# A change to a kernel

A Trainium2 kernel in raw Bass. Each change is traced through the code before it is run; then its result is given, and at the end why.

## The inputs

From the reference program:

~~~python
D_MODEL = 1024
BATCH = 1
SEQ = 1024
DEPTH = 1
CHUNK = 64
QUERY_BLOCK = 128
FOX_HEAD_DIM = 64
N_FOX_HEADS = (D_MODEL // 2) // FOX_HEAD_DIM
D_FOX = N_FOX_HEADS * FOX_HEAD_DIM
GDN_HEAD_DIM = 128
N_GDN_HEADS = (D_MODEL // 2) // GDN_HEAD_DIM
D_GDN = N_GDN_HEADS * GDN_HEAD_DIM
D_MIX = D_FOX + D_GDN
CONV_K = 4
D_FF = 4 * D_MODEL
EPS = 1e-6
PROJ_SIZES = (D_FOX, D_FOX, D_FOX, N_FOX_HEADS, D_GDN, D_GDN, D_GDN, N_GDN_HEADS, N_GDN_HEADS, D_GDN)
D_PROJ = sum(PROJ_SIZES)
kernel_name = "fox_gdn_hymba_sandwich_block"
_drawn_inputs = setup_inputs
def setup_inputs(seed: int = 0) -> dict:
    key = jax.random.key(seed)
    ks = jax.random.split(key, 16)
    f32 = jnp.float32
    def gain(k, n):
        return 1.0 + 0.1 * jax.random.normal(k, (n,), f32)
    x = jax.random.normal(ks[0], (BATCH, SEQ, D_MODEL), f32)
    pre_mix_norm = gain(ks[1], D_MODEL)
    w_in = jax.random.normal(ks[2], (D_MODEL, D_PROJ), f32) * D_MODEL ** -0.5
    fox_f_bias = 3.0 + 0.5 * jax.random.normal(ks[3], (N_FOX_HEADS,), f32)
    fox_out_norm = gain(ks[4], FOX_HEAD_DIM)
    gdn_conv_w = jax.random.normal(ks[5], (CONV_K, 3 * D_GDN), f32) * CONV_K ** -0.5
    gdn_a_log = jnp.log(jax.random.uniform(ks[6], (N_GDN_HEADS,), f32, 1.0, 16.0))
    dt = jnp.exp(jax.random.uniform(ks[7], (N_GDN_HEADS,), f32, np.log(1e-3), np.log(1e-1)))
    gdn_dt_bias = dt + jnp.log(-jnp.expm1(-dt))
    gdn_out_norm = gain(ks[8], GDN_HEAD_DIM)
    w_out = jax.random.normal(ks[9], (D_MIX, D_MODEL), f32) * D_MIX ** -0.5
    post_mix_norm = gain(ks[10], D_MODEL)
    pre_mlp_norm = gain(ks[11], D_MODEL)
    w_up = jax.random.normal(ks[12], (D_MODEL, D_FF), f32) * D_MODEL ** -0.5
    w_down = jax.random.normal(ks[13], (D_FF, D_MODEL), f32) * D_FF ** -0.5
    post_mlp_norm = gain(ks[14], D_MODEL)
    return {"x": x, "pre_mix_norm": pre_mix_norm, "w_in": w_in, "fox_f_bias": fox_f_bias,
            "fox_out_norm": fox_out_norm, "gdn_conv_w": gdn_conv_w, "gdn_a_log": gdn_a_log,
            "gdn_dt_bias": gdn_dt_bias, "gdn_out_norm": gdn_out_norm, "w_out": w_out,
            "post_mix_norm": post_mix_norm, "pre_mlp_norm": pre_mlp_norm, "w_up": w_up,
            "w_down": w_down, "post_mlp_norm": post_mlp_norm}
def setup_inputs(seed=0):
    import zlib
    import numpy as np
    out = dict(_drawn_inputs(seed))
    spreads = {}
    factors = {}
    for name, (base, spread) in spreads.items():
        noise = np.random.default_rng([zlib.crc32(name.encode()), seed]).standard_normal(out[name].shape)
        drawn = base * np.exp(spread * noise) if base else spread * noise
        out[name] = __import__('jax').numpy.asarray(drawn.astype(out[name].dtype))
    for name, factor in factors.items():
        out[name] = (out[name] * factor).astype(out[name].dtype)
    return out
~~~

## The kernel

This version passes the check below. Parts that the changes do not touch are left out, as marked.

~~~python
from contextlib import ExitStack
import concourse.bass as bass
from concourse import mybir
F32 = mybir.dt.float32
F32R = mybir.dt.float32r
BF16 = mybir.dt.bfloat16
ALU = mybir.AluOpType
ACT = mybir.ActivationFunctionType
AX_X = mybir.AxisListType.X
P = 128
SEQ = 1024
D = 1024
KT = D // P
NT = SEQ // P
HALF = SEQ // 2
D_FF = 4 * D
FT = D_FF // P
CHUNK = 64
NCHUNK = SEQ // CHUNK
FOX_HEADS, FOX_DIM = 8, 64
# ... lines 21 to 23 left out
TAPS = 4
EPS = 1e-6
# ... lines 26 to 36 left out
CQ, CK, CV, CZ = range(4)
ROW_CUM, ROW_BETA, ROW_G, ROW_REST = 0, 32, 64, 96
BETA, MINUS_G, G_EXP, G_REST = range(4)
# ... lines 40 to 55 left out
PREP_UNITS = [(0, 10), (0, 11), (0, 12), (0, 13), (1, 0), (1, 1), (1, 2), (1, 3)]
SCAN_UNITS = [4, 5, 6, 7, 8, 9]
# ... lines 58 to 64 left out
        for _ in range(count):
# ... lines 66 to 93 left out
def numbered(names):
    return {name: n + 1 for n, name in enumerate(names)}
FILLS = [s for s in PREP_FILLS if s[0] not in ("gl", "decay")]
FILL = numbered(FILLS)
# ... lines 98 to 111 left out
    elif _w in ACT_READS:
        _act.append(_s)
    elif _w in DVE_READS:
# ... lines 115 to 155 left out
def build(nc, x, pre_mix_norm, w_in, fox_f_bias, fox_out_norm, gdn_conv_w, gdn_a_log,
# ... lines 157 to 163 left out
    with ExitStack() as ctx:
        def sem(name):
            return ctx.enter_context(nc.semaphore(name))
# ... lines 167 to 169 left out
        def banks(first, count=1):
            return ps[:, first * 512:(first + count) * 512]
# ... lines 172 to 177 left out
        big_hi = big.enter_context(nc.sbuf_tensor("big_hi", [P, KT, SEQ], F32R, side="right"))
# ... lines 179 to 330 left out
        TAIL_HALF = NT + NT // 2
# ... lines 332 to 336 left out
        def bank(f):
# ... lines 338 to 345 left out
        def placed(name, at, shape, dt=F32):
            return nc.alloc_sbuf_tensor_at(name, shape, dt, offset=at)
        HT = NT // 2
        HK = KT // 2
        FP = FT // 2
        act_dram = nc.dram_tensor("act_dram", (8, FP, P, HALF), F32, kind="Internal").ap()
        xn_dram = nc.dram_tensor("xn_dram", (SEQ, D), F32, kind="Internal").ap()
# ... lines 353 to 359 left out
        x_t = [placed(f"x_t{s}", 118912 + 4096 * s, [P, D]) for s in range(2)]
        y_buf = [placed(f"y_buf{s}", 127104 + 4096 * s, [P, D]) for s in range(2)]
        post_mix_row = placed("post_mix_row", 135296, [P, D])
        pre_mlp_row = placed("pre_mlp_row", 139392, [P, D])
        halves = placed("halves", 143488, [P, 2])
# ... lines 365 to 370 stand in the diff
        bt_raw = {6: h_raw[:, 0:HK, :], 7: h_t3[:, :, :], 5: h_t1[:, :, :], 4: h_raw[:, HK:KT, :], 3: h_b22[:, :, :]}
        w_top = w_raw
# ... lines 373 to 381 left out
        c22 = [placed(f"c22_{s}", 94336 + 2048 * s, [P, HALF]) for s in range(2)]
        c21 = [placed(f"c21_{s}", 98432 + 2048 * s, [P, HALF]) for s in range(2)]
# ... lines 384 to 390 stand in the diff
        db_lo = [placed(f"db_lo{s}", at + 6144, [P, HALF], F32R) for s, at in enumerate(D_AT)]
        wd = {(0, 0): placed("wd11", 45184, [P, FP, HALF]), (1, 0): placed("wd21", 147424, [P, FP, HALF]),
# ... lines 393 to 401 stand in the diff
        late_loaded = sem("late_loaded")
        x_late_loaded = [sem(f"x_late_loaded{s}") for s in range(2)]
# ... lines 404 to 408 left out
        o_square = sem("o_square")
        o_mean = sem("o_mean")
        o_power = sem("o_power")
# ... lines 412 to 427 left out
        up_done = sem("up_done")
        p1_copied = sem("p1_copied")
        c11_relu = sem("c11_relu")
        c11_ready = sem("c11_ready")
        c_step = sem("c_step")
        act_sums = sem("act_sums")
        act_stored = [sem(f"act_stored{s}") for s in range(2)]
        a_loaded = [sem(f"a_loaded{s}") for s in range(4)]
        wd_loaded = [sem(f"wd_loaded{s}") for s in range(8)]
        t_ready = sem("t_ready")
        d_hi_ready = sem("d_hi_ready")
        d_lo_ready = sem("d_lo_ready")
        d_done = sem("d_done")
# ... lines 441 to 447 stand in the diff
        SLOT_LOADS = [loads_before(GDN_HEADS, KT - 2) + NT // 2, loads_before(GDN_HEADS, KT - 1) + NT // 2]
        W_OUT_SPLIT = gemm_block(GDN_HEADS, KT)
        def head_loop_over(eng):
            eng.wait_ge(stored, 32 + 32 * GDN_HEADS)
        def mixed_banks(t):
            return banks(6, 2) if t == 1 else fox_s
        def out_banks(t):
            return banks(2 * (t % 2), 2)
        NPRE = 3
        BEFORE = [(0, 1), (1, 1), (0, 2), (1, 2), (2, 1), (2, 2)]
        UP_ORDER = list(BEFORE)
        SPLIT_ORDER = list(BEFORE)
        def up_turns(f):
            return (6, 7, 5, 4, 3) if f < NPRE else (1, 6, 7, 5, 2, 4, 3)
        for f in range(FP):
            SPLIT_ORDER += [(f, i) for i in up_turns(f)]
            UP_ORDER += [(f, i) for i in ((1, 6, 2, 7, 5, 4, 3) if f == FP - 1 else up_turns(f))]
        UP, SPLIT = numbered(UP_ORDER), numbered(SPLIT_ORDER)
# ... lines 466 to 474 left out
        def splits_after(f, i):
            if f + 1 == FP:
                return ()
            count, target = SPLIT[(0, 3)], 0
            for g in range(f + 1):
                for j in up_turns(g):
                    count = max(count, target)
                    target = SPLIT[(g + 1, j)] if (g + 1, j) not in BEFORE else 0
                    if (g, j) == (f, i):
                        return SPLIT_ORDER[count:max(count, target)]
        S_ORDER = (5, 6, 7, 3)
# ... lines 486 to 494 left out
        def c_count(f, what):
            return 8 * f + C_ORDER.index(what) + 1
# ... lines 497 to 499 left out
        BT = numbered(BT_ORDER)
        BT_COLS = (slice(0, 3 * P), slice(3 * P, 4 * P))
        def up_weights(f, i):
# ... lines 503 to 510 left out
            return s_w[:, S_ORDER.index(i), :, :]
        def wait_up_weights(eng, f, i):
            if i in (1, 2):
                first = (f, i) in BEFORE
                eng.wait_ge(top_loaded[top_slot(f, first)], 16 * top_count(f, first))
            elif i == 4:
# ... lines 517 to 542 stand in the diff
            sp.dma_start(x_in[0][:, :], x[0:P, :]).then_inc(x_loaded[0], 16)
            sp.dma_start(pre_row[:, :], pre_mix_norm.rearrange("(a d) -> a d", a=1).to_broadcast([P, D])).then_inc(pre_row_loaded, 16)
# ... lines 545 to 673 left out
            def store_act(f, i):
# ... lines 675 to 677 left out
                elif i == 2:
                    sp.wait_ge(c_step, c_count(f, "c21r"))
                elif i == 1:
                    sp.wait_ge(c11_ready, f + 1)
                else:
                    tile = s_act[i]
                    sp.wait_ge(act_sums, 4 * f + (7, 5, 6, 3).index(i) + 1)
                sp.dma_start(act_dram[i, f, :, :], tile[:, :]).then_inc(act_stored[f % 2], 16)
# ... lines 686 to 690 left out
            def load_a(n):
                p, kf = divmod(n, FP)
                if n >= 4:
                    sp.wait_ge(d_lo_ready, 2 * (n - 4) + 2)
                if p == 0:
# ... lines 696 to 709 stand in the diff
                sp.dma_start(wd[quadrant][:, kf, :], w_down[(FP * r + kf) * P:(FP * r + kf + 1) * P, c * HALF:(c + 1) * HALF]).then_inc(wd_loaded[j % 8], 16)
            sp.wait_ge(u_lo_ready, SPLIT[(FP - 1, 4)])
            sp.wait_ge(s_ready, 4 * FP)
            for n in range(4):
                load_a(n)
            sp.wait_ge(up_done, UP[(FP - 1, 2)])
            for j in range(WD_AHEAD):
# ... lines 717 to 742 stand in the diff
        def _(act):
            def unit(u, jn):
# ... lines 745 to 747 left out
                src = gemm_ps[:, act_out]
                if b == NB - 1:
                    act.wait_ge(gemm_done, g * 2 + n + 1)
                    for hh in range(2):
                        hr = head_rows(hh)
                        nc.scalar.activation(k_split[hh][hr, act_out], src[hr, :], ACT.Copy).then_inc(k_hi_ready, 1)
# ... lines 754 to 756 left out
                if b in CONV_BLOCKS:
                    idx = 2 * CONV_BLOCKS.index(b) + n
# ... lines 759 to 765 left out
                else:
                    act.wait_ge(gemm_done, g * 2 + n + 1)
                    dst = {0: v_fox[:, act_out], 1: c_raw[:, CZ, act_out], 5: q_fox[:, act_out]}[b]
# ... lines 769 to 1050 left out
            for f in range(FP):
                for i in up_turns(f):
                    if i == 1:
                        p1_out(f)
                    elif i == 2:
                        c11_out(f)
# ... lines 1057 to 1063 stand in the diff
                    act.wait_ge(u_lo_ready, SPLIT[(FP - 1, 4)])
# ... lines 1065 to 1105 stand in the diff
                g = gemm_block(jn, b)
                dve.wait_ge(w_hi_ready, g + 1)
                dve.wait_ge(w_lo_ready, g)
                nc.vector.tensor_tensor(w_lo[slot_of(b)][:, :, :], w_raw[slot_of(b)][:, :, :], w_hi[slot_of(b)][:, :, :].bitcast(F32),
                                        ALU.subtract).then_inc(w_lo_ready, 1)
            def head_taps_copy(jn):
                src = conv_all[:, :].rearrange("p (t k h) -> p t k h", t=TAPS, k=3)[:, :, :, bass.ds(jn, 1)]
                nc.vector.tensor_copy(taps[:, :, :], src.rearrange("p t k h -> p t (k h)")).then_inc(head_taps, 1)
            def unit(u, jn, first_tap=0, last_tap=TAPS - 1):
                b, n = u // 2, u % 2
                if b == NB - 1:
                    cols = slice(n * HALF, (n + 1) * HALF)
                    for hh in range(2):
                        hr, other = head_rows(hh), head_rows(1 - hh)
                        dve.wait_ge(k_hi_ready, (jn * 4 + 2 * n) + hh + 1)
                        step = nc.vector.tensor_tensor(k_split[hh][other, cols], gemm_ps[hr, cols], k_split[hh][hr, cols].bitcast(F32), ALU.subtract)
# ... lines 1122 to 1127 left out
                dst = c_raw[:, kind, n * HALF:(n + 1) * HALF]
# ... lines 1129 to 1137 left out
            def x_lo_part(t):
                dve.wait_ge(x_hi, t + 1)
                cols = slice(t * P, (t + 1) * P)
# ... lines 1141 to 1343 left out
            def t3_part(t):
                cols = slice((t - HT) * P, (t - HT + 1) * P)
# ... lines 1346 to 1366 left out
            def up_lo(f, i):
                r = ring_of(f, i)
                dve.wait_ge(u_hi_ready, SPLIT[(f, i)])
                nc.vector.tensor_tensor(ring_lo[r][:, :, :], up_weights(f, i), ring_hi[r][:, :, :].bitcast(F32), ALU.subtract).then_inc(u_lo_ready, 1)
            def bt_lo_part(i, part):
                cols = BT_COLS[part]
                dve.wait_ge(bt_hi_ready, BT[(i, part)])
                nc.vector.tensor_tensor(bt_lo[i][:, :, cols], bt_raw[i][:, :, cols], bt_hi[i][:, :, cols].bitcast(F32), ALU.subtract).then_inc(bt_lo_ready, 1)
# ... lines 1375 to 1388 left out
            up_lo(0, 1)
            t1_part(NT - 2)
            out_mean(NT - 1, 0)
            up_lo(1, 1)
# ... lines 1393 to 1395 left out
            up_lo(0, 2)
            out_mean(NT - 1, 1)
            up_lo(1, 2)
# ... lines 1399 to 1414 stand in the diff
            def relu_square(f, what, tile):
                dve.wait_ge(c_step, c_count(f, what) - 1)
                nc.vector.scalar_tensor_tensor(out=tile[:, :], in0=tile[:, :], scalar=0.0, in1=tile[:, :], op0=ALU.max, op1=ALU.mult).then_inc(c_step, 1)
            def c_out(f, i):
                dve.wait_ge(up_done, UP[(f, i)])
                if i == 6:
                    dve.wait_ge(p1_copied, f + 1)
                    psum_add(f, "u2", "b", p1_buf[f % 3][:, :], u2_buf[:, :])
                elif i == 7:
                    dve.wait_ge(c_step, c_count(f, "u2"))
                    psum_add(f, "u3", "c", u2_buf[:, :], u3_buf[:, :])
                elif i == 5:
                    if f >= 2:
                        dve.wait_ge(act_sums, 4 * (f - 2) + 4)
                        dve.wait_ge(act_stored[f % 2], 112 * (f // 2))
                    dve.wait_ge(c_step, c_count(f, "u3"))
                    psum_add(f, "c22", "d", u3_buf[:, :], c22[f % 2][:, :])
                    relu_square(f, "c22r", c22[f % 2])
                elif i == 4:
                    psum_add(f, "c21", "c", u2_buf[:, :], c21[f % 2][:, :])
                    relu_square(f, "c21r", c21[f % 2])
# ... lines 1436 to 1500 stand in the diff
            nc.gpsimd.memset(row_bias[:, :], 0.0).then_inc(params_cleared, 1)
# ... lines 1502 to 1585 left out
            def power(n):
                col = (n // 2 + NT * (n % 2)) if n < 2 * NT else n
                pool.wait_ge(o_mean, n + 1)
                nc.gpsimd.tensor_tensor(o_rs[:, col:col + 1], o_ms[:, col:col + 1], halves[:, 0:1], ALU.pow).then_inc(o_power, 1)
            def t24_part(t):
                cols = slice((t - HT) * P, (t - HT + 1) * P)
# ... lines 1592 to 1596 left out
            def s_part(f, i):
                top, bot = w_top[f % 2], w_bot[f % 2]
                a11, a12, a21, a22 = top[:, 0:HK, :], top[:, HK:KT, :], bot[:, 0:HK, :], bot[:, HK:KT, :]
                dst = s_w[:, S_ORDER.index(i), :, :]
# ... lines 1601 to 1614 left out
            def act_sum_part(f):
# ... lines 1616 to 1623 left out
                nc.gpsimd.tensor_tensor(s_act[6][:, :], s_act[5][:, :], a11, ALU.subtract).then_inc(act_sums, 1)
                pool.wait_ge(act_sums, 4 * f + 3)
                nc.gpsimd.tensor_tensor(s_act[3][:, :], a12, s_act[6][:, :], ALU.subtract).then_inc(act_sums, 1)
            for t in range(NT):
                power(2 * t)
                if t > HT:
                    t24_part(t - 1)
                power(2 * t + 1)
# ... lines 1632 to 1639 left out
            for f in range(FP):
                if f + 2 < FP:
# ... lines 1642 to 1682 stand in the diff
                rhs_hi = big_hi[:, k, n * HALF:(n + 1) * HALF]
                rhs_lo = big_lo[:, k, n * HALF:(n + 1) * HALF]
                acc = banks(n)
                nc.tensor.matmul(acc, w_hi[s][:, k, :], rhs_hi, start=(k == 0), stop=False)
                nc.tensor.matmul(acc, w_hi[s][:, k, :], rhs_lo, start=False, stop=False)
                last = nc.tensor.matmul(acc, w_lo[s][:, k, :], rhs_hi, start=False, stop=(k == KT - 1))
                if k == KT - 1:
                    last.then_inc(gemm_done, 1)
# ... lines 1691 to 1708 left out
            for t in range(NT):
# ... lines 1710 to 1712 left out
                for k in range(KT):
                    last = nc.tensor.transpose(banks(2 + 2 * (t % 2), 2)[:, k * P:(k + 1) * P], x_n[t % 2][:, k * P:(k + 1) * P], ident)
# ... lines 1715 to 1726 left out
            for t in range(NT):
                last = nc.tensor.transpose(banks(2, 2)[:, t * P:(t + 1) * P], gate_rows[:, t * P:(t + 1) * P], ident)
# ... lines 1729 to 1732 left out
            def four_products(f, lhs, rhs):
                for i in range(4):
                    last = nc.tensor.matmul(bank(f)[:, i * P:(i + 1) * P], lhs(i), rhs(i), start=True, stop=True)
                last.then_inc(filled, 1)
            def four_turned(f, src):
                for i in range(4):
                    last = nc.tensor.transpose(bank(f)[:, i * P:(i + 1) * P], src(i), ident)
# ... lines 1740 to 1892 left out
            for t in range(NT):
# ... lines 1894 to 1898 left out
                for n in range(2):
                    acc = banks(2 * (t % 2) + n)
                    cols = slice(n * HALF, (n + 1) * HALF)
                    for k in range(KT):
                        nc.tensor.matmul(acc, m_hi[t % 2][:, k, :], big_hi[:, k, cols], start=(k == 0), stop=False)
                        nc.tensor.matmul(acc, m_hi[t % 2][:, k, :], big_lo[:, k, cols], start=False, stop=False)
                        last = nc.tensor.matmul(acc, m_lo[t % 2][:, k, :], big_hi[:, k, cols], start=False, stop=(k == KT - 1))
# ... lines 1906 to 1908 left out
            def up(f, i):
                first = i in (1, 6, 7, 5)
                r = ring_of(f, i)
                acc = {1: "a", 2: "a", 6: "b", 7: "c", 4: "c", 5: "d", 3: "d"}[i]
                acc = banks((0, 4, 5)[f]) if (f, i) in BEFORE else c_bank(f, acc)
# ... lines 1914 to 1938 left out
                elif i == 1:
                    pe.wait_ge(c11_relu, f - 1)
                elif i == 6:
                    pe.wait_ge(c_step, c_count(f - 2, "u2"))
                elif i == 7:
                    pe.wait_ge(c_step, c_count(f - 2, "c21"))
                else:
                    pe.wait_ge(c_step, c_count(f - 2, "c12"))
                if f == 0 and i in (4, 3):
                    pe.wait_ge(bt_lo_ready, BT[(i, 1)])
                for k in range(HK):
                    nc.tensor.matmul(acc, ring_hi[r][:, k, :], b_hi[:, k, :], start=(first and k == 0), stop=False, skip_group_check=True)
                    nc.tensor.matmul(acc, ring_hi[r][:, k, :], b_lo[:, k, :], start=False, stop=False, skip_group_check=True)
                    last = nc.tensor.matmul(acc, ring_lo[r][:, k, :], b_hi[:, k, :], start=False, stop=(k == HK - 1), skip_group_check=True)
                last.then_inc(up_done, 1)
# ... lines 1954 to 1956 left out
                up(f, i)
# ... lines 1958 to 1982 stand in the diff
                    if m == 0:
                        pe.wait_ge(d_lo_ready, 2 * n + 2)
                    last = d_product(n, m, False, n == NSTEP - 1)
                last.then_inc(d_tile_done, 1)
_INS = ['x', 'pre_mix_norm', 'w_in', 'fox_f_bias', 'fox_out_norm', 'gdn_conv_w', 'gdn_a_log', 'gdn_dt_bias', 'gdn_out_norm',
        'w_out', 'post_mix_norm', 'pre_mlp_norm', 'w_up', 'w_down', 'post_mlp_norm']
_OUTS = [((1, SEQ, D), 'float32')]
# ... lines 1990 to 2024 left out
~~~

## The check

Each version is built for the chip and then run in the instruction-level simulator with its race detector on. The run must end, and the outputs must be finite and agree with the reference within bounds. A version can fail by a data race, a semaphore race, a deadlock, NaN or inf, wrong values, a read of memory that it has not written, or a refusal by the build. The simulator fills memory that was never written with NaN and refuses most reads of bytes that still belong to an earlier tile.

## Change 1, to the kernel above

~~~diff
--- before.py
+++ after.py
@@ -365,6 +365,7 @@
         o_ss = placed("o_ss", 143520, [P, 3 * NT])
         o_ms = placed("o_ms", 143616, [P, 3 * NT])
         o_rs = placed("o_rs", 143712, [P, 3 * NT])
+        top_ss = placed("top_ss", 143808, [P, HT])
         BT_AT = {6: 147424, 7: 163808, 5: 180192, 4: 196576, 3: 212960}
         bt_hi = {i: placed(f"bt_hi{i}", at, [P, HK, HALF], F32R) for i, at in BT_AT.items()}
         bt_lo = {i: placed(f"bt_lo{i}", at + 8192, [P, HK, HALF], F32R) for i, at in BT_AT.items()}
@@ -384,7 +385,7 @@
         c12 = [placed(f"c12_{s}", 102528 + 2048 * s, [P, HALF]) for s in range(2)]
         s_act = {i: placed(f"s_act{i}", 106624 + 2048 * n, [P, HALF]) for n, i in enumerate((7, 5, 6, 3))}
         a_raw = [placed(f"a_raw{s}", 20608 + 2048 * s, [P, HALF]) for s in range(4)]
-        D_AT = (28800, 36992, 180192, 188384, 196576, 204768)
+        D_AT = (28800, 36992, 127104, 77952, 86144, 94336, 102528)
         da_hi = [placed(f"da_hi{s}", at, [P, HALF], F32R) for s, at in enumerate(D_AT)]
         da_lo = [placed(f"da_lo{s}", at + 2048, [P, HALF], F32R) for s, at in enumerate(D_AT)]
         db_hi = [placed(f"db_hi{s}", at + 4096, [P, HALF], F32R) for s, at in enumerate(D_AT)]
@@ -393,9 +394,7 @@
               (1, 1): placed("wd22", 180192, [P, FP, HALF]), (0, 1): placed("wd12", 77952, [P, FP, HALF])}
         c_bot = placed("c_bot", 110720, [P, HT, D])
         c_top = placed("c_top", 212960, [P, HT, D])
-        t_tmp = [placed(f"t_tmp{s}", 127104 + 2048 * s, [P, HALF]) for s in range(2)]
-        u_buf = placed("u_buf", 131200, [P, HT, HALF])
-        sq_buf = [placed(f"sq_buf{s}", 131200 + 4096 * s, [P, D]) for s in range(2)]
+        sq_buf = placed("sq_buf", 135296, [P, D])
         post_mlp_row = placed("post_mlp_row", 139392, [P, D])
         xn_top = placed("xn_top", 45184, [P, HT, D])
         xn_bot = placed("xn_bot", 61568, [P, HT, D])
@@ -441,7 +440,9 @@
         d_tile_done = sem("d_tile_done")
         evac_act = sem("evac_act")
         evac_dve = sem("evac_dve")
-        evac_pool = sem("evac_pool")
+        p1_tile_done = sem("p1_tile_done")
+        top_weighted = sem("top_weighted")
+        top_sum = sem("top_sum")
         final_step = sem("final_step")
         final_ready = sem("final_ready")
         out_stored = sem("out_stored")
@@ -517,26 +518,36 @@
                 eng.wait_ge(bot_loaded[f % 2], 16 * (f // 2 + 1))
             else:
                 eng.wait_ge(s_ready, s_count(f, i))
-        PASSES = (1, 2, 3, 7, 5, 6, 4)
+        PASSES = (1, 2, 6, 7, 5, 4, 3)
+        SET_OF = (0, 0, 1, 0, 1, 0, 1)
         NSTEP = len(PASSES) * FP
         LAST = 4
-        WD_ORDER = ((0, 0), (1, 0), (1, 1), (0, 1))
+        NSLOT = 3
+        WD_ORDER = [((0, 0), kf) for kf in range(FP)] + [(q, kf) for kf in range(FP) for q in ((1, 0), (1, 1), (0, 1))]
+        WD = numbered(WD_ORDER)
         WD_AHEAD = 6
-        FINAL_Z = 3 * HT
-        FINAL_V = 5 * HT
         def d_slot(n):
-            return n % 2 if n < NSTEP - LAST else 2 + n - (NSTEP - LAST)
+            return n % NSLOT if n < NSTEP - LAST else NSLOT + n - (NSTEP - LAST)
         def d_bank(p, m):
-            return banks(4 * (p % 2) + m)
+            return banks(4 * SET_OF[p] + m)
         def wd_wait(eng, quadrant, kf):
-            j = WD_ORDER.index(quadrant) * FP + kf
+            j = WD[(quadrant, kf)] - 1
             eng.wait_ge(wd_loaded[j % 8], 16 * (j // 8 + 1))
+        def t_count(i, kf):
+            return 3 * FP + kf + 1 if i == 5 else 3 * kf + {7: 1, 6: 2, 4: 3}[i]
         def d_moving(n):
             p, kf = divmod(n, FP)
-            quadrant = {1: (0, 0), 2: (1, 0), 3: (1, 1), 5: (0, 1), 6: (0, 1)}.get(PASSES[p])
-            return t_tmp[n % 2][:, :] if quadrant is None else wd[quadrant][:, kf, :]
-        def t_count(n):
-            return n - 3 * FP + 1
+            quadrant = {1: (0, 0), 2: (1, 0), 6: (0, 0), 7: (0, 1), 5: (0, 1), 4: (1, 0), 3: (1, 1)}[PASSES[p]]
+            return wd[quadrant][:, kf, :]
+        def wait_moving(eng, n):
+            p, kf = divmod(n, FP)
+            if PASSES[p] in (1, 2, 3):
+                wd_wait(eng, {1: (0, 0), 2: (1, 0), 3: (1, 1)}[PASSES[p]], kf)
+            else:
+                eng.wait_ge(t_ready, t_count(PASSES[p], kf))
+        E_P1, E_C11, E_U, E_V, E_BACK = (HT * n for n in range(5))
+        def final_tile(n):
+            return HT + n if n < HT else n - HT
         block = ctx.enter_context(nc.Block())
         @block.sync
         def _(sp):
@@ -696,14 +707,11 @@
                     sp.wait_ge(act_stored[kf % 2], 112 * (kf // 2 + 1))
                 sp.dma_start(a_raw[n % 4][:, :], act_dram[PASSES[p], kf, :, :]).then_inc(a_loaded[n % 4], 16)
             def load_wd(j):
-                quadrant, kf = WD_ORDER[j // FP], j % FP
+                quadrant, kf = WD_ORDER[j]
                 if j == FP:
-                    sp.wait_ge(up_done, UP[(FP - 1, 7)])
-                elif j == 2 * FP:
-                    sp.wait_ge(up_done, UP[(FP - 1, 4)])
-                elif j == 3 * FP:
                     sp.wait_ge(up_done, len(UP_ORDER))
                     sp.wait_ge(c_step, 8 * FP)
+                    sp.wait_ge(act_sums, 4 * FP)
                     for s in range(2):
                         sp.wait_ge(act_stored[s], 112 * FP // 2)
                 r, c = quadrant
@@ -717,26 +725,30 @@
                 load_wd(j)
             for i in (4, 2, 1):
                 store_act(FP - 1, i)
+            ahead = WD_AHEAD
             for n in range(4, NSTEP):
-                load_a(n)
-                if n - 4 + WD_AHEAD < 4 * FP:
-                    load_wd(n - 4 + WD_AHEAD)
-                if n == 5:
+                if n == 6:
                     for i in (7, 5, 6, 3):
                         store_act(FP - 1, i)
+                load_a(n)
+                for _ in range(1 if n < 7 else 2):
+                    if ahead < 4 * FP:
+                        load_wd(ahead)
+                        ahead += 1
                 if n == FP:
                     sp.wait_ge(s_ready, 4 * FP)
                     sp.wait_ge(u_lo_ready, len(SPLIT_ORDER))
                     sp.dma_start(post_mlp_row[:, :], post_mlp_norm.rearrange("(a d) -> a d", a=1).to_broadcast([P, D])).then_inc(late_loaded, 16)
-                if n == 5 * FP + 4:
-                    sp.wait_ge(t_ready, 2 * FP)
+                if n == 5 * FP:
+                    sp.wait_ge(t_ready, 4 * FP)
                     for s in range(2):
                         sp.wait_ge(xn_stored[s], 16 * HT)
                     sp.dma_start(xn_top[:, :, :], xn_dram[0:HALF, :].rearrange("(t p) d -> p t d", p=P)).then_inc(late_loaded, 16)
                     sp.dma_start(xn_bot[:, :, :], xn_dram[HALF:SEQ, :].rearrange("(t p) d -> p t d", p=P)).then_inc(late_loaded, 16)
-            for t in range(NT):
+            for n in range(NT):
+                t = final_tile(n)
                 src = c_top[:, t, :] if t < HT else c_bot[:, t - HT, :]
-                sp.wait_ge(final_ready, t + 1)
+                sp.wait_ge(final_ready, n + 1)
                 sp.dma_start(out[t * P:(t + 1) * P, :], src).then_inc(out_stored, 16)
             sp.wait_ge(out_stored, 16 * NT)
         @block.scalar
@@ -1057,7 +1069,6 @@
                     for g, j in splits_after(f, i):
                         up_hi(g, j)
             def d_hi(n):
-                p, kf = divmod(n, FP)
                 s = d_slot(n)
                 act.wait_ge(a_loaded[n % 4], 16 * (n // 4 + 1))
                 if n == 0:
@@ -1065,41 +1076,76 @@
                     act.wait_ge(s_ready, 4 * FP)
                 elif n == 1:
                     act.wait_ge(up_done, UP[(FP - 1, 2)])
-                elif s < 2:
-                    act.wait_ge(d_done, n - 1)
+                elif n == 2:
+                    act.wait_ge(up_done, UP[(FP - 1, 7)])
+                    act.wait_ge(act_stored[0], 112 * FP // 2)
+                elif s < NSLOT:
+                    act.wait_ge(d_done, n - NSLOT + 1)
                 else:
-                    act.wait_ge(t_ready, t_count(6 * FP - 1))
+                    act.wait_ge(d_lo_ready, 2 * 5 * FP)
                 nc.scalar.activation(da_hi[s][:, :], a_raw[n % 4][:, :], ACT.Copy).then_inc(d_hi_ready, 1)
-                if p < 3:
-                    wd_wait(act, WD_ORDER[p], kf)
+                wait_moving(act, n)
+                nc.scalar.activation(db_hi[s][:, :], d_moving(n), ACT.Copy).then_inc(d_hi_ready, 1)
+            def p1_twice(m):
+                if m < HT - 1:
+                    act.wait_ge(p1_tile_done, m + 1)
                 else:
-                    act.wait_ge(t_ready, t_count(n))
-                nc.scalar.activation(db_hi[s][:, :], d_moving(n), ACT.Copy).then_inc(d_hi_ready, 1)
-            def d_evac(p, m):
-                dst = {0: u_buf[:, m, :], 2: c_top[:, m, HALF:D], 3: c_bot[:, m, 0:HALF]}.get(p)
-                if dst is not None:
-                    act.wait_ge(d_done, FP * (p + 1))
-                    nc.scalar.activation(dst, d_bank(p, m), ACT.Copy).then_inc(evac_act, 1)
-            def final_square(t):
-                src = c_top[:, t, :] if t < HT else c_bot[:, t - HT, :]
-                if t < HT:
-                    act.wait_ge(evac_dve, FINAL_V)
-                    act.wait_ge(evac_pool, 2 * HT)
-                else:
-                    act.wait_ge(evac_pool, 2 * HT)
-                    act.wait_ge(evac_dve, FINAL_V + (t - HT) + 1)
-                if t >= 2:
-                    act.wait_ge(o_square, 2 * NT + t - 1)
-                nc.scalar.activation(sq_buf[t % 2][:, :], src, ACT.Square, accum_out=o_ss[:, 2 * NT + t:2 * NT + t + 1]).then_inc(o_square, 1)
+                    act.wait_ge(d_done, FP)
+                if m == 0:
+                    act.wait_ge(c_step, 8 * FP)
+                nc.scalar.activation(banks(4 + m), banks(m), ACT.Copy).then_inc(evac_act, 1)
+            def c11_block(m):
+                act.wait_ge(d_done, 2 * FP)
+                nc.scalar.activation(c_top[:, m, 0:HALF], banks(m), ACT.Copy).then_inc(evac_act, 1)
+            def u_block(m):
+                act.wait_ge(d_done, 3 * FP)
+                for s in range(2):
+                    act.wait_ge(act_stored[s], 112 * FP // 2)
+                nc.scalar.activation(c_bot[:, m, HALF:D], banks(4 + m), ACT.Copy).then_inc(evac_act, 1)
+            def v_block(m):
+                act.wait_ge(d_done, 4 * FP)
+                nc.scalar.activation(c_bot[:, m, 0:HALF], banks(m), ACT.Copy).then_inc(evac_act, 1)
+            def u_back(m):
+                act.wait_ge(evac_act, E_V + m + 1)
+                nc.scalar.activation(banks(m), c_bot[:, m, HALF:D], ACT.Copy).then_inc(evac_act, 1)
+            def bottom_square(m):
+                act.wait_ge(evac_dve, HT + m + 1)
+                if m >= 1:
+                    act.wait_ge(o_square, 2 * NT + m)
+                nc.scalar.activation(sq_buf[:, :], c_bot[:, m, :], ACT.Square, accum_out=o_ss[:, 2 * NT + m:2 * NT + m + 1]).then_inc(o_square, 1)
+            def top_left_square(m):
+                act.wait_ge(top_sum, m)
+                if m == 0:
+                    act.wait_ge(o_square, 2 * NT + HT)
+                nc.scalar.activation(sq_buf[:, 0:HALF], c_top[:, m, 0:HALF], ACT.Square, accum_out=top_ss[:, m:m + 1]).then_inc(top_sum, 1)
+            def top_right_square(m):
+                n = 2 * NT + HT + m
+                act.wait_ge(d_tile_done, m + 1)
+                act.wait_ge(top_sum, HT)
+                if m >= 1:
+                    act.wait_ge(o_square, n)
+                nc.scalar.activation(sq_buf[:, 0:HALF], banks(4 + m), ACT.Square, accum_out=o_ss[:, n:n + 1]).then_inc(o_square, 1)
             for n in range(NSTEP):
                 d_hi(n)
                 p, k = divmod(n, FP)
-                if p >= 1 and 2 <= k < 2 + HT:
-                    d_evac(p - 1, k - 2)
-                if p == len(PASSES) - 1 and 6 <= k < 6 + HT:
-                    final_square(k - 6)
-            for t in range(HT, NT):
-                final_square(t)
+                if p == 1 and k == 1:
+                    for m in range(HT):
+                        p1_twice(m)
+                if 2 <= k < 2 + HT:
+                    if p == 2:
+                        c11_block(k - 2)
+                    elif p == 3:
+                        u_block(k - 2)
+                    elif p == 4:
+                        v_block(k - 2)
+                elif p == 4 and 6 <= k < 6 + HT:
+                    u_back(k - 6)
+                if p == 6 and 5 <= k < 5 + HT:
+                    bottom_square(k - 5)
+                elif p == 6 and 9 <= k < 9 + HT:
+                    top_left_square(k - 9)
+            for m in range(HT):
+                top_right_square(m)
         @block.vector
         def _(dve):
             def split_lo(jn, b):
@@ -1399,16 +1445,15 @@
             h2_norm(NT - 1)
             bt_lo_part(6, 0)
             bt_lo_part(7, 0)
-            bt_lo_part(5, 0)
             up_lo(2, 1)
             up_lo(2, 2)
+            bt_lo_part(5, 0)
             t1_part(NT - 1)
             t3_part(NT - 1)
             bt_lo_part(4, 0)
             bt_lo_part(3, 0)
             for i in (6, 7, 5, 4, 3):
                 bt_lo_part(i, 1)
-            for i in (6, 7, 5, 4, 3):
                 up_lo(0, i)
             def psum_add(f, what, bank, other, dst):
                 nc.vector.tensor_tensor(dst, c_bank(f, bank), other, ALU.add).then_inc(c_step, 1)
@@ -1436,65 +1481,79 @@
                 elif i == 3:
                     psum_add(f, "c12", "d", u2_buf[:, :], c12[f % 2][:, :])
                     relu_square(f, "c12r", c12[f % 2])
-            for f in range(FP):
-                for i in up_turns(f):
-                    if i > 2:
-                        c_out(f, i)
-                    for g, j in splits_after(f, i):
-                        up_lo(g, j)
             def d_lo(n):
                 s = d_slot(n)
                 dve.wait_ge(d_hi_ready, 2 * n + 1)
                 nc.vector.tensor_tensor(da_lo[s][:, :], a_raw[n % 4][:, :], da_hi[s][:, :].bitcast(F32), ALU.subtract).then_inc(d_lo_ready, 1)
                 dve.wait_ge(d_hi_ready, 2 * n + 2)
                 nc.vector.tensor_tensor(db_lo[s][:, :], d_moving(n), db_hi[s][:, :].bitcast(F32), ALU.subtract).then_inc(d_lo_ready, 1)
-            def d_evac(p, m):
-                bank = d_bank(p, m)
-                if p in (1, 4, 5):
-                    dve.wait_ge(d_done, FP * (p + 1))
-                if p == 1:
-                    dve.wait_ge(evac_act, m + 1)
-                    nc.vector.tensor_tensor(c_top[:, m, 0:HALF], bank, u_buf[:, m, :], ALU.add).then_inc(evac_dve, 1)
-                elif p == 4:
-                    dve.wait_ge(evac_act, 2 * HT + m + 1)
-                    nc.vector.tensor_tensor(c_top[:, m, HALF:D], bank, c_top[:, m, HALF:D], ALU.add).then_inc(evac_dve, 1)
-                    nc.vector.tensor_tensor(c_bot[:, m, HALF:D], bank, c_bot[:, m, 0:HALF], ALU.add).then_inc(evac_dve, 1)
-                elif p == 5:
-                    nc.vector.tensor_tensor(u_buf[:, m, :], bank, u_buf[:, m, :], ALU.add).then_inc(evac_dve, 1)
-                    dve.wait_ge(evac_dve, FINAL_Z + 2 * m + 1)
-                    nc.vector.tensor_tensor(c_top[:, m, HALF:D], c_top[:, m, HALF:D], u_buf[:, m, :], ALU.add).then_inc(evac_dve, 1)
-            def last_evac(m):
-                dve.wait_ge(d_tile_done, m + 1)
-                dve.wait_ge(evac_pool, 2 * HT)
-                nc.vector.tensor_tensor(c_bot[:, m, 0:HALF], c_bot[:, m, 0:HALF], d_bank(len(PASSES) - 1, m), ALU.subtract).then_inc(evac_dve, 1)
-            def final_mean(t):
-                dve.wait_ge(o_square, 2 * NT + t + 1)
-                nc.vector.tensor_scalar(o_ms[:, 2 * NT + t:2 * NT + t + 1], o_ss[:, 2 * NT + t:2 * NT + t + 1], 1.0 / D, EPS, ALU.mult, ALU.add).then_inc(o_mean, 1)
-            def finish(t):
-                y, xn = (c_top[:, t, :], xn_top[:, t, :]) if t < HT else (c_bot[:, t - HT, :], xn_bot[:, t - HT, :])
-                if t == 0:
+            for f in range(FP):
+                for i in up_turns(f):
+                    if (f, i) == (FP - 1, 3):
+                        d_lo(0)
+                    if i > 2:
+                        c_out(f, i)
+                    for g, j in splits_after(f, i):
+                        up_lo(g, j)
+            def c22_block(m):
+                dve.wait_ge(d_done, 5 * FP)
+                dve.wait_ge(evac_act, E_BACK + m + 1)
+                nc.vector.tensor_tensor(c_bot[:, m, HALF:D], banks(4 + m), c_bot[:, m, 0:HALF], ALU.add).then_inc(evac_dve, 1)
+            def c21_block(m):
+                dve.wait_ge(d_done, 6 * FP)
+                nc.vector.tensor_tensor(c_bot[:, m, 0:HALF], banks(m), c_bot[:, m, 0:HALF], ALU.add).then_inc(evac_dve, 1)
+            def bottom_mean(m):
+                n = 2 * NT + m
+                dve.wait_ge(o_square, n + 1)
+                nc.vector.tensor_scalar(o_ms[:, n:n + 1], o_ss[:, n:n + 1], 1.0 / D, EPS, ALU.mult, ALU.add).then_inc(o_mean, 1)
+            def bottom_finish(m):
+                n = 2 * NT + m
+                y = c_bot[:, m, :]
+                if m == 0:
                     dve.wait_ge(late_loaded, 80)
-                dve.wait_ge(o_power, 2 * NT + t + 1)
-                nc.vector.scalar_tensor_tensor(out=y, in0=y, scalar=o_rs[:, 2 * NT + t:2 * NT + t + 1], in1=post_mlp_row[:, :],
+                dve.wait_ge(o_power, n + 1)
+                nc.vector.scalar_tensor_tensor(out=y, in0=y, scalar=o_rs[:, n:n + 1], in1=post_mlp_row[:, :], op0=ALU.mult, op1=ALU.mult).then_inc(final_step, 1)
+                dve.wait_ge(final_step, m + 1)
+                nc.vector.tensor_tensor(y, y, xn_bot[:, m, :], ALU.add).then_inc(final_ready, 1)
+            def top_left_weighted(m):
+                dve.wait_ge(top_sum, m + 1)
+                nc.vector.tensor_scalar(top_ss[:, m:m + 1], top_ss[:, m:m + 1], D * EPS, None, ALU.add).then_inc(top_weighted, 1)
+                nc.vector.tensor_tensor(c_top[:, m, 0:HALF], c_top[:, m, 0:HALF], post_mlp_row[:, 0:HALF], ALU.mult).then_inc(top_weighted, 1)
+            def top_mean(m):
+                n = 2 * NT + HT + m
+                dve.wait_ge(o_square, n + 1)
+                dve.wait_ge(top_weighted, 2 * HT)
+                nc.vector.tensor_scalar(o_ms[:, n:n + 1], o_ss[:, n:n + 1], top_ss[:, m:m + 1], 1.0 / D, ALU.add, ALU.mult).then_inc(o_mean, 1)
+            def top_finish(m):
+                n = 2 * NT + HT + m
+                left, right = c_top[:, m, 0:HALF], c_top[:, m, HALF:D]
+                dve.wait_ge(o_power, n + 1)
+                nc.vector.scalar_tensor_tensor(out=right, in0=banks(4 + m), scalar=o_rs[:, n:n + 1], in1=post_mlp_row[:, HALF:D],
                                                op0=ALU.mult, op1=ALU.mult).then_inc(final_step, 1)
-                dve.wait_ge(final_step, t + 1)
-                nc.vector.tensor_tensor(y, y, xn, ALU.add).then_inc(final_ready, 1)
-            for n in range(NSTEP):
+                nc.vector.scalar_tensor_tensor(out=left, in0=left, scalar=o_rs[:, n:n + 1], in1=xn_top[:, m, 0:HALF],
+                                               op0=ALU.mult, op1=ALU.add).then_inc(final_step, 1)
+                dve.wait_ge(final_step, HT + 2 * m + 2)
+                nc.vector.tensor_tensor(right, right, xn_top[:, m, HALF:D], ALU.add).then_inc(final_ready, 1)
+            for n in range(1, NSTEP):
                 d_lo(n)
                 p, k = divmod(n, FP)
-                if p >= 1 and 2 <= k < 2 + HT:
-                    d_evac(p - 1, k - 2)
-                if p == len(PASSES) - 1:
+                if 2 <= k < 2 + HT:
+                    if p == 5:
+                        c22_block(k - 2)
+                    elif p == 6:
+                        c21_block(k - 2)
+                if p == 6:
+                    if 6 <= k < 6 + HT:
+                        bottom_mean(k - 6)
                     if 7 <= k < 7 + HT:
-                        final_mean(k - 7)
-                    if 8 <= k < 8 + HT:
-                        finish(k - 8)
-            last_evac(0)
-            for t in range(HT, NT):
-                if t + 1 < NT:
-                    last_evac(t + 1 - HT)
-                final_mean(t)
-                finish(t)
+                        bottom_finish(k - 7)
+                    if 10 <= k < 10 + HT:
+                        top_left_weighted(k - 10)
+            top_mean(0)
+            for m in range(HT):
+                if m + 1 < HT:
+                    top_mean(m + 1)
+                top_finish(m)
         @block.gpsimd
         def _(pool):
             nc.gpsimd.memset(w_raw[1][:, :, :], 0.0).then_inc(gate_w_cleared, 1)
@@ -1642,41 +1701,30 @@
                     for i in S_ORDER:
                         s_part(f + 2, i)
                 act_sum_part(f)
-            def t_part(n):
-                p, kf = divmod(n, FP)
-                i = PASSES[p]
+            def t_part(i, kf):
                 b11, b12, b21, b22 = (wd[q][:, kf, :] for q in ((0, 0), (0, 1), (1, 0), (1, 1)))
-                if i in (7, 4):
-                    pool.wait_ge(d_lo_ready, 2 * (n - 2) + 2)
                 if i == 7:
+                    wd_wait(pool, (1, 1), kf)
                     wd_wait(pool, (0, 1), kf)
-                    wd_wait(pool, (1, 1), kf)
-                    nc.gpsimd.tensor_tensor(t_tmp[n % 2][:, :], b22, b12, ALU.subtract).then_inc(t_ready, 1)
-                elif i == 5:
-                    wd_wait(pool, (0, 0), kf)
-                    nc.gpsimd.tensor_tensor(b12, b12, b11, ALU.subtract).then_inc(t_ready, 1)
+                    nc.gpsimd.tensor_tensor(b12, b22, b12, ALU.subtract).then_inc(t_ready, 1)
                 elif i == 6:
-                    pool.wait_ge(d_lo_ready, 2 * (n - FP) + 2)
-                    nc.gpsimd.tensor_tensor(b12, b22, b12, ALU.subtract).then_inc(t_ready, 1)
+                    pool.wait_ge(t_ready, t_count(7, kf))
+                    pool.wait_ge(d_lo_ready, 2 * kf + 2)
+                    nc.gpsimd.tensor_tensor(b11, b12, b11, ALU.add).then_inc(t_ready, 1)
+                elif i == 4:
+                    pool.wait_ge(t_ready, t_count(6, kf))
+                    pool.wait_ge(d_lo_ready, 2 * (FP + kf) + 2)
+                    nc.gpsimd.tensor_tensor(b21, b21, b11, ALU.subtract).then_inc(t_ready, 1)
                 else:
-                    wd_wait(pool, (1, 0), kf)
-                    pool.wait_ge(t_ready, t_count(n - FP))
-                    nc.gpsimd.tensor_tensor(t_tmp[n % 2][:, :], b12, b21, ALU.subtract).then_inc(t_ready, 1)
-            def u_part(m):
-                pool.wait_ge(evac_dve, FINAL_Z + 2 * m + 1)
-                pool.wait_ge(evac_act, 2 * HT + m + 1)
-                nc.gpsimd.tensor_tensor(c_bot[:, m, 0:HALF], c_bot[:, m, 0:HALF], u_buf[:, m, :], ALU.add).then_inc(evac_pool, 1)
-                nc.gpsimd.tensor_tensor(c_bot[:, m, HALF:D], c_bot[:, m, HALF:D], u_buf[:, m, :], ALU.add).then_inc(evac_pool, 1)
-            for n in range(3 * FP, NSTEP):
-                t_part(n)
-                p, k = divmod(n, FP)
-                if p == len(PASSES) - 1:
-                    if 2 <= k < 2 + HT:
-                        u_part(k - 2)
-                    if 8 <= k < 8 + HT:
-                        power(2 * NT + k - 8)
-            for t in range(HT, NT):
-                power(2 * NT + t)
+                    pool.wait_ge(d_lo_ready, 2 * (3 * FP + kf) + 2)
+                    nc.gpsimd.tensor_tensor(b12, b22, b11, ALU.subtract).then_inc(t_ready, 1)
+            for kf in range(FP):
+                for i in (7, 6, 4):
+                    t_part(i, kf)
+            for kf in range(FP):
+                t_part(5, kf)
+            for n in range(NT):
+                power(2 * NT + n)
         @block.tensor
         def _(pe):
             def unit_part(s, n, k):
@@ -1958,25 +2006,34 @@
             def d_product(n, m, start, stop):
                 s, acc = d_slot(n), d_bank(n // FP, m)
                 cols = slice(m * P, (m + 1) * P)
-                nc.tensor.matmul(acc, da_hi[s][:, cols], db_hi[s][:, :], start=start, stop=False)
-                nc.tensor.matmul(acc, da_hi[s][:, cols], db_lo[s][:, :], start=False, stop=False)
-                return nc.tensor.matmul(acc, da_lo[s][:, cols], db_hi[s][:, :], start=False, stop=stop)
+                nc.tensor.matmul(acc, da_hi[s][:, cols], db_hi[s][:, :], start=start, stop=False, skip_group_check=True)
+                nc.tensor.matmul(acc, da_hi[s][:, cols], db_lo[s][:, :], start=False, stop=False, skip_group_check=True)
+                return nc.tensor.matmul(acc, da_lo[s][:, cols], db_hi[s][:, :], start=False, stop=stop, skip_group_check=True)
+            def banks_ready(p, m):
+                if p == 0 and m == 0:
+                    pe.wait_ge(c_step, c_count(FP - 2, "c12"))
+                    pe.wait_ge(c11_relu, FP - 1)
+                elif p == 1:
+                    pe.wait_ge(evac_act, E_P1 + m + 1)
+                elif m > 0:
+                    return
+                elif p == 3:
+                    pe.wait_ge(evac_act, E_C11 + HT)
+                elif p == 4:
+                    pe.wait_ge(evac_act, E_U + HT)
+                elif p == 5:
+                    pe.wait_ge(evac_act, E_BACK + HT)
+                elif p == 6:
+                    pe.wait_ge(evac_dve, HT)
             for n in range(NSTEP - LAST):
                 p, kf = divmod(n, FP)
                 pe.wait_ge(d_lo_ready, 2 * n + 2)
-                if kf == 0:
-                    if p == 0:
-                        pe.wait_ge(c_step, c_count(FP - 2, "c12"))
-                        pe.wait_ge(c11_relu, FP - 1)
-                    elif p == 1:
-                        pe.wait_ge(c_step, c_count(FP - 1, "c12"))
-                        pe.wait_ge(c11_relu, FP)
-                    elif PASSES[p - 2] in (1, 3, 7):
-                        pe.wait_ge(evac_act, HT * (1 + (0, 2, 3).index(p - 2)))
-                    else:
-                        pe.wait_ge(evac_dve, {1: HT, 4: 3 * HT}[p - 2])
                 for m in range(HT):
-                    last = d_product(n, m, kf == 0, kf == FP - 1)
+                    if kf == 0:
+                        banks_ready(p, m)
+                    last = d_product(n, m, kf == 0 and p in (0, 3), kf == FP - 1)
+                    if n == FP - 1 and m < HT - 1:
+                        last.then_inc(p1_tile_done, 1)
                 last.then_inc(d_done, 1)
             for m in range(HT):
                 for n in range(NSTEP - LAST, NSTEP):
~~~

### Trace

1. The diff, hunk by hunk.
- Adds `top_ss` at 143808, 16 bytes per partition.
- `D_AT` goes to seven slots: 28800, 36992, 127104, then four inside `wd12` (77952 to 110720).
- Drops `t_tmp` and `u_buf`; one `sq_buf` at 135296.
- Swaps `evac_pool` for `p1_tile_done`, `top_weighted`, `top_sum`.
- New `PASSES`, `SET_OF`, `NSLOT = 3`, `WD_ORDER`, `t_count`, `wait_moving`.
- `load_wd`: new gate at j = 16, then two loads per step from n = 7. The store order and output order move.
- ACT: `d_hi` waits, PSUM copies, squares.
- DVE: `bt_lo`/`up_lo` reordered, `d_lo(0)` earlier, new evacuations and finish.
- Pool: in-place `t_part`; `u_part` gone.
- PE: `banks_ready`, and `start` true only in passes 0 and 3.

2. Algebra. Is the Winograd form still right? Pool writes b12 = B22-B12, then b11 = B22-B12+B11, then b21 = B21-b11, and last b12 = B22-b11 = B12-B11. These are the factors of products 7, 6, minus 4 and 5. Banks 0-3 hold P1, then P1+P2 = C11. Banks 4-7 hold P1+P6 = U, then U+P5, then U+P5+P3 = C12. P7 goes to `c_bot` left; U returns to banks 0-3 and gets -P4. `c22_block` forms U+P5+P7, and `c21_block` forms U-P4+P7. Values close.

3. PSUM bits. Passes 2 and 5 accumulate onto ACT-written data. The Trainium skill's PSUM page says engine writes do not touch the bits and that a matmul without the first flag adds where they are set. Banks 0-3 have them from pass 3. For banks 4-7 they come from earlier full-bank `up` matmuls; `c_bank` is left out, but the p0 wait on f = 14 and the `c_step` 128 wait in `p1_twice` fit f = 15 using banks 4-7. No contradiction is printed.

4. Bank conflicts. `p1_twice(m)` reads bank m after `p1_tile_done` m+1 (or `d_done` 16 for m = 3), while PE is on a later bank. Pass 1 waits `evac_act` m+1. Pass 3 waits 8, pass 4 waits 12, pass 5 waits 20, pass 6 waits `evac_dve` 4. The ACT increments come in the order P1, C11, U, V, back: 4 each, totals 4, 8, 12, 16, 20. `top_right_square(m)` waits `d_tile_done` m+1, and DVE reads that bank only after `o_power`. Closed.

5. Slots. `d_hi(n)` waits `d_done` n-2, so step n-3 is finished: n = 3 waits 1, n = 50 waits 48, n = 107 waits 105. Steps 108 to 111 use 77952 upward; `d_lo_ready` 160 says pass 4 has finished reading b12, and its `t_ready` waits put Pool's writes earlier. Slot 2 at 127104 waits `up_done` of (15,7) and all even stores; its former occupants are in omitted lines. Moving `d_lo(0)` ahead of `c_out(15,3)` drops an implied wait on `up_done` (15,3); who owns 28800 then is omitted too.

6. Pool dependencies. `t6` waits `d_lo_ready` 2kf+2 (pass 0 has read b11), `t4` waits 2(16+kf)+2, `t5` waits 2(48+kf)+2. The counts 3kf+1, +2, +3 and 48+kf+1 match the issue order. `xn_top` and `xn_bot` overwrite `wd11` after `t_ready` 64 and `load_a(80)`. Closed.

7. Does SP deadlock? `load_wd` 6 and 7 go at n = 4 and 5, 8 at n = 6, then 9,10 at n = 7, 11,12 at 8, 13,14 at 9, 15,16 at 10. The gate at 16 wants `act_stored` 896, whose last four stores went out at n = 6. j = 61, needed at step 31, is issued at n = 33, which waits only for `d_lo(29)`. j = 63 goes at n = 34, which waits for `d_lo(30)`. No cycle.

8. Are the eight `wd_loaded` semaphores still one load each? `load_wd(j)` increments `wd_loaded[j % 8]` by 16, and `wd_wait` wants `16 * (j // 8 + 1)`. So j+8 may be issued only once j is known to have landed. In the old code j+8 went out at n = j+6, after `load_a(j+6)` had waited for `d_lo(j+2)`, a step beyond the use of j: safe.

9. The new rate, pair by pair. j = 8 goes at n = 6 after `d_lo(2)`: 0 landed. j = 12 goes at n = 8 after `d_lo(4)`: 4 landed. j = 13 goes at n = 9 after `load_a(9)` waited `d_lo_ready` 12, so `d_lo(5)`: 5 landed. j = 14 goes in the same iteration, and its partner is 6. No wait for load 6 stands before `d_lo(5)`; ACT waits for load 6 only in `d_hi(6)`. So for 6 and 14, which both raise `wd_loaded[6]`, SP's wait does not name load 6.

10. Does another wait close that pair? At n = 9 SP's only waits come through `load_a(9)` and earlier ones: `d_lo_ready`, `act_sums`, `act_stored`. Next, the `j = 16` gate names `up_done`, `c_step`, `act_sums` and `act_stored`, none proving load 8.

11. Later it gets wider. j = 48 is quadrant (0,1), kf = 10, waited for by Pool alone before pass 3. j = 56 is issued at n = 30, after `d_lo(26)`, which pass 1 reaches without that Pool work. Both raise `wd_loaded[0]`, and Pool's wait for 112 can be met by a mix.

12. Is one queue an order? The Trainium skill's DMA page says completion is not FIFO per issuing engine, and that two DMAs in flight sharing one semaphore let a wait pass before the earlier one has fully landed. All wd loads come from SP, and for 48 and 56 nothing else printed supplies the order.

13. Finish. `o_mean` and `o_power` run from 17 to 24, bottom first; `top_mean` waits `top_weighted` 8; `final_step` goes 1 to 4 then 4+2m+2; `final_tile` sends rows 4 to 7 first. `top_ss` has one writer per column before each read. `late_loaded` 80 still covers the same late loads. Closed.

14. Weighing. Algebra, banks, slots and finish close where the lines are printed; the omitted owners in step 5 remain minor doubts. The fault that rests on printed lines is the lost one-load-per-semaphore rule, as for loads 48 and 56, which a race detector should report as a wait that different increments can meet. A detector that takes same-queue DMAs as ordered would let it through. The forecast is a semaphore race.

Verdict before the run: it fails with a semaphore race (chance of passing: 30 in 100).

### Result

The version failed with a semaphore race.

~~~text
SemaphoreRace: SP (I-760) increments semaphore 211:wd_loaded1 from 48 to 64 and is not ordered after Pool (I-6766)'s wait for it >= 48, which can be met by SP (I-740) (incremented it to 48) and also by this update: on hardware the wait may pass after either.
~~~

## Trying a fix

Steps 8 to 11 found this fault. On `wd_loaded1`, Pool's `>= 48` is load 17, (1,1) at kf 0; the increment 48 to 64 is load 25, issued at n = 15. `load_wd` must itself wait until load j-8 has landed, which covers every pair.

~~~diff
--- before.py
+++ after.py
@@ -709,4 +709,6 @@
             def load_wd(j):
                 quadrant, kf = WD_ORDER[j]
+                if j >= 8:
+                    sp.wait_ge(wd_loaded[j % 8], 16 * (j // 8))
                 if j == FP:
                     sp.wait_ge(up_done, len(UP_ORDER))
~~~

Load j now starts only after SP has counted load j-8, so its increment follows all that any earlier ACT or Pool wait counted. Load j-8 is already issued and needs nothing later from SP, so no cycle appears; counts and space stay unchanged. The main risk is a second fault hidden so far in the later passes, or in the omitted owners of step 5. Slots, banks and finish counts close on the printed lines. Chance of passing: 80 in 100.

The patched version passed the check.

The pass confirms the cause: with SP's wait for load j-8 the check finds neither this race nor a hidden second fault. The patched version was not run on a chip. It cures the fault by ordering load j's increment after the increments that earlier waits counted. It keeps the new load order and the two `load_wd` calls per step; SP's in-order wait also holds the `load_a` calls behind it. The try's "must itself wait" is too strong: an SP wait on something that follows every ACT and Pool wait for load j-8 would also give the order. It repeats an order that pairs such as 0 and 8 already had.

## Why change 1 failed

The rule comes from the message, with one widening: an increment that could meet a `>=` wait in place of one that the wait counted must be ordered after that wait or after the increments that it counted. The Trainium skill's DMA page gives the reason: loads from one queue need not complete in order. Before the change, load j served step j, so SP's wait on DVE's later step followed the first wait for load j, ACT's or Pool's; Pool's later waits for the same loads counted increments that SP's wait also followed. After it, load 25 goes out behind `d_lo(11)`, which needs neither load 17 nor Pool's wait for it. On a chip Pool could subtract stale bytes; the failing version was not run on one.

The trace in hindsight. The forecast was right. Steps 8 to 12 decided it: reused `wd_loaded` semaphores, the doubled rate and no completion order on one queue. Step 11 has the mechanism of the message, a Pool wait that SP does not follow, on another pair of loads. The pair 6 and 14 of step 9 is ordered through `load_a(5)`, issued behind load 6, and the message does not name it.

Step 8, "a step beyond the use of j": false, `d_lo(j+2)` is two steps beyond. Step 10, "SP's only waits": false, SP earlier also waits on `up_done`, `u_lo_ready`, `s_ready`, `c_step` and `c11_ready`; none proves load 6. Step 4, "while PE is on a later bank": false for m = 3, where `d_done` 16 means that PE has finished all four banks of pass 0; the order comes from pass 1's `evac_act` m+1 waits. Step 13, "one writer per column": false, ACT's `accum_out` and then DVE's `top_left_weighted` both write each `top_ss` column, in an order that `top_sum` gives. Step 13, "rows 4 to 7": false, `final_tile` numbers tiles of 128 rows. Step 5, "its former occupants are in omitted lines": false in part, the placing of `y_buf` at 127104 is printed.

The doubts of steps 3 and 5 rested on left-out lines; the patched version keeps that code and passes the check, which settles nothing for a chip.

To carry over. When a change speeds up or reorders loads that share rotating semaphores, check for each reuse that the later load's increment is ordered after either the consumer's wait for the earlier load, including consumers on another engine, or the increments that this wait counted.
